# A change to a kernel

A Trainium2 kernel in raw Bass. Each change is traced through the code before it is run; then its result is given, and at the end why.

## The inputs

From the reference program:

~~~python
D_MODEL = 1024
BATCH = 1
SEQ = 256
DEPTH = 2
N_A_LAYERS = DEPTH // 2
N_B_LAYERS = DEPTH - N_A_LAYERS
LRU_WIDTH = 1280
LRU_BLOCK = 256
LRU_HEADS = LRU_WIDTH // LRU_BLOCK
CONV_WIDTH = 4
LRU_C = 8.0
N_HEADS = 8
N_KV_HEADS = 4
HEAD_DIM = 128
KV_GROUP = N_HEADS // N_KV_HEADS
MOBA_BLOCK = 256
MOBA_TOPK = 3
Q_CHUNK = 16
REL_BUCKETS = 32
REL_MAX_DIST = 128
D_FF = -(-8 * D_MODEL // (3 * 256)) * 256
RMS_EPS = 1e-6
NEG_INF = -1e30
N_META = 16
CHUNK = 128
PAD = CHUNK - N_META
EPS = 1e-6
CONV_A_WIDTH = D_MODEL
CONV_A_K = 3
SSD_HEAD_DIM = 64
SSD_HEADS = D_MODEL // SSD_HEAD_DIM
SSD_INNER = SSD_HEADS * SSD_HEAD_DIM
SSD_GROUPS = 4
SSD_STATE = 128
SSD_CONV_K = 4
SSD_CONV_DIM = SSD_INNER + 2 * SSD_GROUPS * SSD_STATE
RET_HEADS = 4
RET_QK_DIM = 256
RET_V_DIM = D_MODEL // RET_HEADS
RET_WIDTH = RET_HEADS * RET_V_DIM
ROPE_BASE = 10000.0
SB_HEADS = 8
SB_HEAD_DIM = D_MODEL // SB_HEADS
SB_WIDTH = SB_HEADS * SB_HEAD_DIM
N_BRANCH = 4
BRANCH_WIDTH = D_MODEL
def setup_inputs(seed=0):
    out = dict(first_inputs(seed))
    for name, value in second_inputs(seed + 1).items():
        if name != "x":
            out[name + "_2"] = value
    return out
def setup_inputs(seed=0):
    import zlib
    import numpy as np
    out = dict(_drawn_inputs(seed))
    spreads = {}
    factors = {'norm_mix': 4.208,
     'norm_ffn': 3.295,
     'lru_b_gates': 8.0,
     'kv_mod_b': 3.901,
     'kv_norm': 8.0,
     'ssd_conv_b_2': 2.855,
     'ssd_norm_2': 3.995,
     'norm_ffn_post_2': 3.164}
    for name, (base, spread) in spreads.items():
        noise = np.random.default_rng([zlib.crc32(name.encode()), seed]).standard_normal(out[name].shape)
        drawn = base * np.exp(spread * noise) if base else spread * noise
        out[name] = __import__('jax').numpy.asarray(drawn.astype(out[name].dtype))
    for name, factor in factors.items():
        out[name] = (out[name] * factor).astype(out[name].dtype)
    return out
~~~

## The kernel

This version passes the check below. Parts that the changes do not touch are left out, as marked.

~~~python
from collections import namedtuple
from contextlib import ExitStack
import numpy as np
import concourse.bass as bass
from concourse import mybir
F32 = mybir.dt.float32
F32R = mybir.dt.float32r
ALU = mybir.AluOpType
ACT = mybir.ActivationFunctionType
AX = mybir.AxisListType
P = 128
D = 1024
SEQ = 256
META = 16
TOK = META + SEQ
# ... lines 16 to 18 left out
FF = 2816
FT = FF // P
EPS = 1e-6
BANKS = 4
NS = 8
HI_AHEAD = 6
LO_AHEAD = 5
KB = 8
KEYS = ((0, 128), (128, 128), (256, 16))
SEG = ((0, 0, 272), (272, 128, 144), (416, 256, 16))
PACK = 432
MOD_SECTIONS = 14
MOD_TILES = MOD_SECTIONS * DT8
MOD_FIRST = 2 * DT8
# ... lines 33 to 38 left out
for _name, _w in PARAMS:
    PCOL[_name] = _n
    _n += _w
PCOLS = _n
CONSTS = [("ident", 128), ("suffix", 128), ("incl", PACK), ("strict", PACK), ("decay", 4 * PACK),
          ("cos", TOK), ("sin", TOK)]
CCOL, _n = {}, 0
for _name, _w in CONSTS:
    CCOL[_name] = _n
    _n += _w
CCOLS = _n
BIASW = 384
# ... lines 51 to 60 stand in the diff
        self.count = {s: self.units for s in SIGNALS.get(kind, ())}
        if raw and kind in ("act", "vtok"):
            self.count["gated"] = raw
        if raw and kind == "glu":
            self.count["gated"] = self.count["joined"] = raw // 2
    def order(self):
        if self.kind in ("merge", "merge_split"):
            return [(t, 0) for t in (0, 2, 4, 6, 1, 3, 5, 7)] + \
                [(4 * i + j, 0) for i in range(2, self.n // 4) for j in (0, 2, 1, 3)]
        if len(self.parts) > 1:
            return [(4 * i + j, q) for i in range(self.n // 4) for q in range(len(self.parts)) for j in range(4)]
        return [(t, 0) for t in range(self.n)]
    def groups(self):
        if self.kind in ("merge", "merge_split"):
            return [[x] for x in self.seq[:4]] + [self.seq[4:6], self.seq[6:8]] + [[x] for x in self.seq[8:]]
        return [self.seq[:self.lead]] + [[x] for x in self.seq[self.lead:]]
SHIFT = {"mix0": 0, "ffn0": 24, "kv": 48, "mix1": 64, "ffn1": 88}
RAW_AT = {4: (0, 1), 5: (2, 3), 6: (4,), 7: (5, 6)}
SIGNALS = {"conv_split": ("mixed", "high", "low"), "conv_silu": ("mixed", "high"), "vtok": ("turned", "copied"),
           "glu": ("high", "low"), "conv_gate": ("high", "low"), "merge_split": ("mixed", "high", "low"),
           "rotate": ("mixed",)}
def plan():
    seq = dict(off=META, T=SEQ)
    ph = [Phase("lru_x", "conv_split", 10, lead=4, mods=8, **seq), Phase("lru_gates", "gates", 10, "XC", (4,), mods=6, **seq),
# ... lines 85 to 97 stand in the diff
               Phase(f"up_a{l}", "merge", 16, "HY", l=l, **tail),
               Phase(f"dt{l}", "dt", 1, l=l), Phase(f"s_x{l}", "conv_silu", 8, l=l),
               Phase(f"s_bc{l}", "conv_silu", 8, l=l, t0=8), Phase(f"s_z{l}", "act", 8, l=l),
               Phase(f"r_q{l}", "rotate", 8, l=l), Phase(f"r_k{l}", "rotate", 8, l=l),
               Phase(f"up_b{l}", "merge", 16, "HB", l=l, **tail),
               Phase(f"r_v{l}", "vtok", 8, l=l), Phase(f"r_g{l}", "act", 8, l=l),
               Phase(f"up_c{l}", "merge", 16, "HY", l=l, **tail),
               Phase(f"b_v{l}", "vtok", 8, l=l), Phase(f"b_kq{l}", "act", 16, l=l),
               Phase(f"up_d{l}", "merge_split", 16, "HY", l=l, **tail),
               Phase(f"mix_out{l}", "act", 8, "M", l=l, norm=f"post{l}", lead=4, **tail),
               Phase(f"ffn_up{2 + l}", "glu", 44, l=l, lead=4, raw=44, raw_of=f"fpre{l}", raw_rhs="H", **tail),
               Phase(f"ffn_down{2 + l}", "act", 8, "F", (8, 8, 6), l=l, norm=f"fpost{l}", **tail)]
    count = {s: 0 for s in ("mixed", "high", "low", "turned", "copied", "gated", "joined")}
    used, first, g = [0] * BANKS, 0, 0
    for p in ph:
# ... lines 113 to 116 left out
        tiles = list(dict.fromkeys(t for t, _ in p.order()))
        p.bank, p.use = [0] * p.n, [0] * p.n
        for i, t in enumerate(tiles):
            p.bank[t] = b = (first + i) % BANKS
# ... lines 121 to 123 left out
        first = (first + p.n + p.n % 2) % BANKS
        p.seq = []
        for t, q in p.order():
            p.seq.append(Chunk(g, t, q, sum(p.parts[:q]), p.parts[q], q == len(p.parts) - 1, g % NS, g // NS))
            g += 1
        m = len(p.seq)
        if p.kind == "resid":
            m = [x.g for x in p.seq if x.t == 4][-1] - p.seq[0].g
        p.mods_at = [(i + 1) * p.mods // m - i * p.mods // m if i < m else 0 for i in range(len(p.seq))]
    at = MOD_FIRST
    for p in ph:
        p.mod_tiles = []
        for n in p.mods_at:
            p.mod_tiles.append(list(range(at, at + n)))
            at += n
    assert at == MOD_TILES, at
    return ph
class Own:
# ... lines 142 to 146 left out
    def wait(self, ins=None, back=0):
        if ins is not None:
            self.mark(ins)
        self.eng.wait_ge(self.sem, self.n - back)
def flat(buf, t, off, n):
    if len(buf.shape) == 2:
        pitch = 384 if buf.shape[1] == 8 * 384 else TOK
        at = t * pitch + off
        return buf[:, at:at + n]
    return buf[:, t, off:off + n]
def col(buf, c):
    return buf[:, c:c + 1]
def two_layer_pair(nc, a, out):
# ... lines 160 to 162 left out
    with ctx:
        base = nc.sbuf_base + 31 & ~31
        top = [base]
        def place(name, shape, dt=F32, at=None):
            size = int(np.prod(shape[1:])) * 4
            if at is None:
                at = top[0]
                top[0] = at + (size + 31 & ~31)
            assert at + size <= nc.sbuf_usable_end, (name, at + size - nc.sbuf_usable_end)
            return nc.alloc_sbuf_tensor_at(name, shape, dt, offset=at)
        raw_at = top[0]
        raw = place("raw", [P, NS, KB * P])
        w_lo = place("w_lo", [P, NS, KB * P], F32R, at=raw_at)
        w_hi = place("w_hi", [P, NS, KB * P], F32R)
# ... lines 177 to 182 left out
        BT = place("bias_t", [P, 8, SEQ], at=m_at)
        M2 = place("lru_m2", [P, LT - 2, SEQ], at=m_at)
        OH = place("onehot", [32, BIASW], at=m_at)
        RB = place("rel_bias", [32, 8], at=m_at + 4 * BIASW)
        BR = place("bias_row", [8, BIASW], at=m_at + 8 * BIASW)
        CI = place("conv_in", [P, BANKS, TOK + 4])
        CO = place("conv_out", [P, BANKS, TOK])
        ACS = place("acs", [16, TOK])
        RSTD = place("rstd", [P, TOK])
        PV = place("params", [P, PCOLS])
        CS = place("consts", [P, CCOLS])
        ONES = place("ones", [P, P])
        MOD = place("mod", [P, MOD_TILES])
        MACC = place("mod_acc", [P, MOD_TILES])
        SM = place("small", [P, 224])
# ... lines 198 to 204 stand in the diff
        META8, SUM2 = tiles("meta_scaled", [P, DT8, META], 46), tiles("sum2", [P, TOK], 47)
        MW8 = place("mod_raw_first", [P, MOD_FIRST, D], at=region)
        MW = tiles("mod_raw", [P, MOD_RING, D], 50)
        CBC = place("silu_c", [P, D], at=region + (50 * TOK * 4 + 31 & ~31) + MOD_RING * D * 4)
        XCh, XCl = tiles("xc_hi", [P, LT, TOK], 0, F32R), tiles("xc_lo", [P, LT, TOK], LT, F32R)
        YB, XC = tiles("y_branch", [P, LT, SEQ], 20), tiles("xc", [P, LT, SEQ], 30)
        LA = tiles("lru_a", [P, LT, SEQ], 40)
        Yh, Yl = tiles("y_hi", [P, DT8, TOK], 0, F32R), tiles("y_lo", [P, DT8, TOK], 8, F32R)
        AK, AQ = tiles("a_k", [P, 4, SEQ], 16), tiles("a_q", [P, 8, SEQ], 20)
        AV = tiles("a_v", [P, 2, 512], 28)
        AL, APT = tiles("a_logits", [P, 2, 384], 32), tiles("a_probs_t", [P, 2, 384], 35)
        U = tiles("u", [P, DT8, TOK + 2], 16)
        XS, BC, Z = tiles("s_xs", [P, 8, TOK], 16), tiles("s_bc", [P, 8 * TOK], 24), tiles("s_z", [P, 8, TOK], 32)
        XT = tiles("s_xdt", [P, 3, D], 40)
        CB = tiles("s_cb", [P, 4, PACK], 0)
        SE = tiles("s_decay", [P, 3, PACK], 6.4)
        SQ, SR = tiles("s_squares", [P, 2, TOK], 11.3), tiles("s_roots", [P, 2, TOK], 13.4)
        YBh, YBl = tiles("yb_hi", [P, DT8, TOK], 16, F32R), tiles("yb_lo", [P, DT8, TOK], 32, F32R)
        AB = tiles("acs_rows", [P, 8, TOK], 24)
        SD = tiles("s_dt", [16, 7, TOK], 6.4)
        RSQ, RRT = tiles("r_squares", [P, 8, TOK], 43.2), tiles("r_roots", [P, 4, TOK], 39.2)
        RQ, RK = tiles("r_q", [P, 8 * TOK], 51.3), tiles("r_k", [P, 8 * TOK + P - 16], 59.3)
        RV, RG, RP = tiles("r_v", [P, 3, D], 16), tiles("r_g", [P, 8, TOK], 28), tiles("r_p", [P, 2, PACK], 36)
        BK, BV, BQ = tiles("b_k", [P, 8 * 384], 16), tiles("b_v", [P, 3, D], 28), tiles("b_q", [P, 8 * TOK], 40)
        ZS, SA, SS, SW = (tiles(n, [P, 2, PACK], 48 + 4 * i) for i, n in enumerate(("b_z", "b_a", "b_s", "b_w")))
        Mh, Ml = tiles("m_hi", [P, DT8, TOK], 16, F32R), tiles("m_lo", [P, DT8, TOK], 24, F32R)
        bank = [ctx.enter_context(nc.psum_tensor(f"stream{i}", [P, 512], F32)) for i in range(BANKS)]
        B = [ctx.enter_context(nc.psum_tensor(f"side{i}", [P, 512], F32)) for i in range(4)]
        def sem(name):
            return ctx.enter_context(nc.semaphore(name))
# ... lines 235 to 259 left out
        stat_no = {n: i for i, n in enumerate(["mix0", "ffn0", "kv", "ffn1", "pre0", "post0", "fpre0", "fpost0", "pre1",
                                               "post1", "fpre1", "fpost1"])}
        raw_first, at = {}, 0
        for n in ("ffn0", "kv", "ffn1", "pre0", "fpre0", "pre1", "fpre1"):
            raw_first[n] = at + (n in SHIFT or n == "pre0")
            at = raw_first[n] + DT8
# ... lines 266 to 287 left out
        def make_low(eng, g):
# ... lines 289 to 292 left out
            eng.tensor_tensor(w_lo[:, x.slot, 0:x.kb * P], raw[:, x.slot, 0:x.kb * P],
                              w_hi[:, x.slot, 0:x.kb * P].bitcast(F32), ALU.subtract).then_inc(lo_ready, 1)
        block = ctx.enter_context(nc.Block())
        @block.sync
        def _(sp):
# ... lines 298 to 304 left out
            def load(p, x):
# ... lines 306 to 308 left out
                sp.dma_start(raw[:, x.slot, 0:x.kb * P], src[:, x.at * P:(x.at + x.kb) * P])\
                    .then_inc(raw_ready[x.slot], 16)
            sp.dma_start(CBC[:, :], a["c"].to_broadcast([P, D])).then_inc(loaded["c"], 16)
            sp.dma_start(PV[:, :], a["params"]).then_inc(loaded["params"], 16)
            sp.dma_start(MOD[:, :], a["mod_b"]).then_inc(loaded["mod_b"], 16)
# ... lines 314 to 323 left out
            for p, x in chunks_all[4:]:
# ... lines 325 to 329 left out
                if p.name.startswith("s_bc") and x is p.seq[4]:
# ... lines 331 to 334 left out
                if p.name.startswith("r_q") and x is p.seq[7]:
                    sp.wait_ge(side["cb_done"], 4 * (p.l + 1))
                    sp.dma_start(AB[:, :, :], acs_rows[p.l][8:16].unsqueeze(0).to_broadcast([P, 8, TOK])).then_inc(side["acs_high"], 16)
                if p.name == "lru_x" and x is p.seq[-1]:
                    sp.wait_ge(side["bias_row"], 1)
                    sp.dma_start(bias_rows, BR[:, :].unsqueeze(1).to_broadcast([8, P, BIASW])).then_inc(side["bias_out"], 16)
                if p.name == "ffn_up0" and x is p.seq[12]:
# ... lines 342 to 353 left out
        def _(pool):
            own = Own(pool, pool_own)
            def add_up(sem_, first, src, total, off, n, done):
                for k in range(1, DT8):
                    pool.wait_ge(sem_, first + k + 1)
                    before = src[:, 0, off:off + n] if k == 1 else total[:, 0:n]
                    ins = pool.tensor_tensor(total[:, 0:n], before, src[:, k, off:off + n], ALU.add)
                    if k < DT8 - 1:
                        own.wait(ins)
                    else:
                        ins.then_inc(done, 1)
            for p in ph:
                if p.name == "ffn_down1":
                    pool.wait_ge(squares2, 1)
                    add_up(squares2, 1, M, SUM2, 0, TOK, squares2_added)
                if p.name.startswith("mix_out"):
                    add_up(squares, 8 * stat_no[f"fpre{p.l}"], S8, SUM1, p.off, p.T, squares_added)
                if p.name == "ffn_down2":
                    add_up(squares, 8 * stat_no["pre1"], S8, SUM1, 0, TOK, squares_added)
        @block.tensor
        def _(pe):
            def three(ps, x, wcol, rhs, k, off, n, first, last):
                W = slice(wcol * P, (wcol + 1) * P)
# ... lines 377 to 382 stand in the diff
                pe.wait_ge(bank_free[s], p.use[t])
                if t % 2 == 0:
                    pe.wait_ge(sig["low"], by["lru_x"].base["low"] + t + 2)
                for g in range(2):
                    for k in range(2):
                        last = three(bank[s][:, g * SEQ:(g + 1) * SEQ], x, 2 * g + k, rhs_of["XC"],
                                     2 * (t // 2) + k, 0, SEQ, k == 0, k == 1)
                last.then_inc(chunk_done, 1)
            def group(p, xs, ready, seen, beside=None):
                for x in xs:
                    pe.wait_ge(lo_ready, x.g + 1)
                    if x.part == 0:
                        pe.wait_ge(bank_free[p.bank[x.t]], p.use[x.t])
                off = 0 if p.rhs == "XC" else p.off
                merge = p.kind in ("merge", "merge_split")
                for k in range(max(x.kb for x in xs)):
                    if beside is not None and k in beside:
                        beside[k]()
                    for x in xs:
                        if k >= x.kb:
                            continue
                        raw = x.t < p.raw
                        if raw:
                            if k + 1 > seen[1]:
                                seen[1] = k + 1
                                pe.wait_ge(raw_lo, raw_first[p.raw_of] + k + 1)
                        elif ready is not None and (not merge or x.t % 2) and x.at + k + 1 > seen[0]:
                            seen[0] = x.at + k + 1
# ... lines 411 to 418 stand in the diff
                s = p.bank[t]
                b = B[t % 2]
                if p.raw:
                    pe.wait_ge(sig["gated"], p.base["gated"] + t + 1)
                else:
                    pe.wait_ge(bank_free[s], p.use[t] + 1)
                pe.wait_ge(sig["copied"], p.base["copied"] + t + 1)
                keys = KEYS if p.T == TOK else KEYS[:2]
                for i, (q, n) in enumerate(keys):
                    last = pe.transpose(b[0:n, i * P:(i + 1) * P], CO[:, s, q:q + n], ident)
                last.then_inc(sig["turned"], 1)
            def sum_up(name, n):
                pe.wait_ge(squares_added, stat_no[name])
                last = pe.matmul(B[0][:, 0:n], ONES[:, :], SUM1[:, 0:n], start=True, stop=True)
                if name == "pre0":
                    last = pe.matmul(B[1][:, 0:TOK], ONES[:, :], SUM2[:, 0:TOK], start=True, stop=True)
                last.then_inc(sum_done, 1)
            def attention():
# ... lines 437 to 442 left out
                def turn_probs(h):
# ... lines 444 to 446 left out
                    for i in range(3):
                        last = pe.transpose(B[2][:, i * P:(i + 1) * P], AL[:, h % 2, i * P:(i + 1) * P], ident)
                    last.then_inc(side["att_t"], 1)
                def values(h):
# ... lines 451 to 453 left out
                    v = slice(h // 2 * P, (h // 2 + 1) * P)
# ... lines 455 to 457 left out
                def head(i):
                    if 2 <= i <= 9:
                        turn_probs(i - 2)
                    if i < 8:
                        pe.wait_ge(bank_free[by["q"].bank[i]], by["q"].use[i] + 1)
# ... lines 463 to 468 left out
            def packed_scores(b, key, kt, q, qt, tiles=1, pitch=TOK):
                for n, (c, q0, w) in enumerate(SEG):
                    for i in range(tiles):
                        at = pitch * (kt + i) + n * P
                        last = pe.matmul(b[:, c:c + w], key[:, at:at + P], q[:, TOK * (qt + i) + q0:TOK * (qt + i) + q0 + w],
                                         start=i == 0, stop=i == tiles - 1)
                return last
            def weighted(b, v, vcols, w):
                for n, (c, q0, m) in enumerate(SEG):
                    last = pe.matmul(b[:, q0:q0 + m], v[:, n, vcols], w[:, c:c + m], start=n == 0, stop=n == 2)
                return last
            def state_space(l):
                def turn_steps():
                    pe.wait_ge(side["dt_acs"], l + 1)
                    for i in range(2):
                        for n, (q, w) in enumerate(KEYS):
                            src = SD[0:16, 6, q:q + w] if i == 0 else ACS[0:16, q:q + w]
                            last = pe.transpose(B[0][0:w, 48 * i + 16 * n:48 * i + 16 * n + 16], src, CS[0:16, 0:16])
                    last.then_inc(side["dt_turned"], 1)
                def turn_x(m):
# ... lines 489 to 495 left out
                    for j in range(4):
                        last = pe.transpose(B[1 + m % 3][0:w, j * P:(j + 1) * P], XS[:, 4 * half + j, q:q + w], ident)
                    last.then_inc(side["x_turned"], 1)
# ... lines 499 to 512 left out
                def outputs(h):
# ... lines 514 to 516 left out
                    weighted(B[h % 3], XT, slice(h // 2 * P, h // 2 * P + P), SE[:, h % 3]).then_inc(side["head_y"], 1)
# ... lines 518 to 532 left out
            def retention(l):
# ... lines 534 to 540 left out
                def outputs(h):
                    pe.wait_ge(side["v_centered"], 4 * l + h + 1)
                    pe.wait_ge(side["ret_p"], 4 * l + h + 1)
                    for e in range(2):
# ... lines 545 to 547 left out
                        weighted(B[2 + e], RV, slice(t * P, (t + 1) * P), RP[:, h % 2]).then_inc(side["ret_y"], 1)
# ... lines 549 to 563 left out
            def stick_breaking(l):
                p = by[f"b_kq{l}"]
                pe.wait_ge(sig["copied"], by[f"b_v{l}"].end["copied"] + 2)
                def scores(h):
                    for t in (2 * h, 2 * h + 1):
                        pe.wait_ge(bank_free[p.bank[t]], p.use[t] + 1)
# ... lines 570 to 585 left out
                def outputs(h):
# ... lines 587 to 589 left out
                    weighted(B[3], BV, slice(h * P, (h + 1) * P), SW[:, h % 2]).then_inc(side["sb_o"], 1)
# ... lines 591 to 599 left out
            def run(name, ready=None, beside=None, inside=None):
                p = by[name]
                seen = [0, 0]
                for i, xs in enumerate(p.groups()):
                    if p.kind == "gates":
                        gates(p, xs[0])
                    else:
                        first = i == 0 and p.raw and p.kind != "vtok"
# ... lines 608 to 627 left out
            for k in range(DT8):
                pe.wait_ge(squares, k + 1)
                last = pe.matmul(B[0][:, 0:SEQ], ONES[:, :], S8[:, k, META:], start=k == 0, stop=k == DT8 - 1)
            last.then_inc(sum_done, 1)
# ... lines 632 to 663 left out
        def _(act):
            own = Own(act, act_own)
            table_set = [None]
            def make_high(g):
# ... lines 668 to 670 left out
                act.wait_ge(raw_ready[x.slot], 16 * (x.gen + 1))
                act.copy(w_hi[:, x.slot, 0:x.kb * P], raw[:, x.slot, 0:x.kb * P]).then_inc(hi_ready, 1)
# ... lines 673 to 684 left out
            def tile(p, x):
# ... lines 686 to 692 left out
                if p.kind in ("conv_split", "conv_silu"):
                    act.wait_ge(chunk_done, done)
                    act.copy(CI[:, s, 3:3 + p.T], bank[s][:, 0:p.T]).then_inc(bank_free[s], 1)
                    if p.kind == "conv_silu":
                        act.wait_ge(bank_free[s], free)
                        act.wait_ge(sig["high"], p.base["high"] + t - 3)
                        act.activation(CO[:, s, 0:p.T], CI[:, s, 0:p.T], ACT.Identity,
                                       bias=col(PV, PCOL["ssd_conv_b"] + 16 * p.l + p.t0 + t),
                                       scale=col(PV, PCOL["ssd_conv_w"] + 64 * p.l + p.t0 + t)).then_inc(tapped, 1)
# ... lines 702 to 712 left out
                elif p.kind == "vtok":
# ... lines 714 to 717 left out
                    act.copy(CO[:, s, 0:p.T], bank[s][:, 0:p.T]).then_inc(bank_free[s], 1)
# ... lines 719 to 722 left out
                elif p.kind == "act":
# ... lines 724 to 730 left out
                    if p.norm:
                        act.activation(flat(S8, t, off, p.T), bank[s][:, 0:p.T], ACT.Square).then_inc(squares, 1)
# ... lines 733 to 739 left out
                if p.kind == "glu" and t < p.raw:
# ... lines 741 to 745 left out
                    else:
                        cut()
                        act.wait_ge(sig["joined"], p.base["joined"] + t // 2 + 1)
                        act.copy(flat(Fh, t // 2, p.off, p.T), CO[:, s - 1, 0:p.T]).then_inc(sig["high"], 1)
# ... lines 750 to 752 left out
                if p.kind in ("glu", "merge", "merge_split") and t % 2 == 0:
                    func = {"glu": ACT.Silu}.get(p.kind, ACT.Sigmoid)
                    act.wait_ge(chunk_done, done)
                    if merge and t >= 8:
                        act.wait_ge(bank_free[p.bank[t - 7]], p.use[t - 7] + 1)
                    if p.name.startswith("up_a") and t == 0:
                        act.wait_ge(sig["low"], by[f"a_b{p.l}"].end["low"])
                    act.activation(CI[:, c, 3:3 + p.T], bank[s][:, 0:p.T], func).then_inc(bank_free[s], 1)
                if p.kind in ("glu", "merge", "merge_split") and t % 2:
# ... lines 762 to 764 left out
                    if p.kind == "glu":
                        act.copy(flat(Fh, q, p.off, p.T), CO[:, c, 0:p.T]).then_inc(sig["high"], 1)
# ... lines 767 to 796 left out
                if p.kind == "resid":
# ... lines 798 to 804 left out
                    if p.norm == "pre0":
                        act.activation(M[:, t, META:], X[:, t, META:], ACT.Square,
                                       scale=col(PV, PCOL["final_norm"] + t)).then_inc(squares2, 1)
                    return
                cut()
            def raw_meta():
                act.wait_ge(scale_ready, scale_no["pre0"] + 1)
# ... lines 812 to 842 left out
            def inverse_root(src, dst, scale, ready, no, done):
                act.wait_ge(ready, no)
                own.wait(act.activation(dst, src, ACT.Ln, bias=SM[:, EPSC:EPSC + 1], scale=scale))
# ... lines 846 to 849 left out
            def root_twice():
                log_exp()
                act.wait_ge(sum_done, stat_no["pre0"] + 1)
                act.activation(RSTD[:, 0:META], B[1][:, 0:META], ACT.Ln, bias=SM[:, EPSC:EPSC + 1], scale=1.0 / D)
                own.wait(act.activation(RSTD[:, META:], B[1][:, META:TOK], ACT.Ln, bias=SM[:, EPSQ:EPSQ + 1], scale=1.0 / D))
                act.activation(RSTD[:, :], RSTD[:, :], ACT.Exp, scale=-0.5).then_inc(rstd_ready, 1)
                inverse_root(B[0][:, 0:SEQ], R1[:, :], 1.0 / D, sum_done, stat_no["pre0"] + 1, root1_ready)
            def high_h(name, k, off, n, dst):
# ... lines 858 to 860 left out
                else:
                    act.activation(dst[:, k, off:off + n], S8[:, k, off:off + n], ACT.Identity,
                                   bias=MOD[:, SHIFT[name] + k:SHIFT[name] + k + 1]).then_inc(h_hi, 1)
# ... lines 864 to 868 left out
            def softplus(z, u, ln, w, no):
                log_exp()
                if no > 1:
                    d = by[f"dt{no - 2}"]
                    act.wait_ge(bank_free[d.bank[0]], d.use[0] + 1)
                own.wait(act.activation(u, z, ACT.Abs))
# ... lines 875 to 886 left out
            def input_factor(t):
                act.wait_ge(side["gate_m2"], t + 1)
                m = M2[:, t, :] if t < 8 else CO[:, t - 8, 0:SEQ]
                own.wait(act.activation(m, m, ACT.Ln, bias=SM[:, EPSC + 1:EPSC + 2]))
# ... lines 891 to 917 left out
            def state_space(l):
                def head(i):
                    if i < 16:
# ... lines 921 to 931 left out
                        own.wait(ins)
# ... lines 933 to 967 left out
            def stick_breaking(l):
                log_exp()
                def soft(h):
# ... lines 971 to 977 left out
                    own.wait(act.activation(SA[:, b, :], SA[:, b, :], ACT.Exp, scale=-1.0))
# ... lines 979 to 1068 left out
        def _(dve):
            own = Own(dve, vec_own)
            tt, ts, stt = dve.tensor_tensor, dve.tensor_scalar, dve.scalar_tensor_tensor
            def low(dst, src, high):
                return tt(dst, src, high.bitcast(F32), ALU.subtract)
            def mod_tile(m):
# ... lines 1075 to 1082 left out
                stt(w, w, 1.0, CBC[:, :], ALU.mult, ALU.mult, accum_out=MACC[:, m:m + 1]).then_inc(mod_done, 1)
                if m % DT8 == DT8 - 1 and m >= MOD_FIRST:
                    mod_section(m // DT8, 1)
            def mod_section(j, n):
                dve.wait_ge(mod_done, DT8 * (j + n))
                c = slice(DT8 * j, DT8 * (j + n))
                own.wait(tt(MOD[:, c], MACC[:, c], MOD[:, c], ALU.add))
            resid_gate = {"lru_out": 16, "ffn_down0": 40, "attn_out": 80, "ffn_down1": 104}
# ... lines 1091 to 1093 left out
            def tile(p, x, mods):
                t, s = x.t, p.bank[x.t]
                done, T = x.g + 1, p.T
                def cut():
                    make_low(dve, x.g + LO_AHEAD)
                    for m in mods:
                        mod_tile(m)
                if not x.final:
                    cut()
                    return
                if t < p.raw:
                    out_of_root(p, x)
                if p.kind in ("conv_split", "conv_silu"):
                    at = t + p.t0
# ... lines 1108 to 1110 left out
                    if p.kind == "conv_split":
                        own.wait(ts(CO[:, s, 0:T], CI[:, s, 0:T], col(PV, w0 + at), col(PV, b0 + at), ALU.mult, ALU.add))
                    else:
                        dve.wait_ge(tapped, 16 * p.l + p.t0 + t + 1)
                    for j in range(1, 4):
                        dst = flat(XC, t, 0, T) if p.kind == "conv_split" and j == 3 else CO[:, s, 0:T]
                        ins = stt(dst, CI[:, s, j:j + T], col(PV, w0 + names[2] * j + at), CO[:, s, 0:T],
                                  ALU.mult, ALU.add)
                        if j < 3:
                            own.wait(ins)
# ... lines 1121 to 1125 left out
                        if t == p.n - 1:
                            low_conv(p, t)
                    return
                if p.kind == "vtok":
                    cut()
                    if t:
                        take_values(p, t - 1)
                    if t == p.n - 1:
                        take_values(p, t)
                    return
                if p.kind == "resid":
                    for k in RAW_AT.get(t, ()):
# ... lines 1138 to 1143 stand in the diff
                c4 = q % BANKS if p.kind in ("merge", "merge_split") else p.bank[t - t % 2]
                if p.kind in ("glu", "merge", "merge_split") and t % 2 and t >= p.raw:
                    dve.wait_ge(chunk_done, done)
                    dve.wait_ge(bank_free[p.bank[t - 1]], p.use[t - 1] + 1)
                    f = CI[:, c4, 3:3 + T]
                    if p.name in ("up_a0", "up_a1"):
                        dst = flat(M, q, p.off, T)
                    else:
                        dst = CO[:, c4, 0:T]
                    tt(dst, f, bank[s][:, 0:T], ALU.mult).then_inc(bank_free[s], 1)
                    if p.kind in ("merge", "merge_split") and not p.name.startswith("up_a"):
                        dve.wait_ge(bank_free[s], p.use[t] + 1)
                        m = flat(M, q, p.off, T)
                        if p.kind == "merge":
                            tt(m, m, dst, ALU.add).then_inc(merged, 1)
                        else:
                            tt(dst, m, dst, ALU.add).then_inc(sig["mixed"], 1)
                if p.kind == "conv_gate":
                    w0 = PCOL["conv_a"] + 24 * p.l
                    own.wait(ts(CO[:, s, 0:T], flat(U, t, 0, T), col(PV, w0 + t), None, ALU.mult))
                    for j in (1, 2):
                        own.wait(stt(CO[:, s, 0:T], flat(U, t, j, T), col(PV, w0 + 8 * j + t), CO[:, s, 0:T],
                                     ALU.mult, ALU.add))
                    dve.wait_ge(chunk_done, done)
                    tt(CI[:, s, 3:3 + T], CO[:, s, 0:T], bank[s][:, 0:T], ALU.mult).then_inc(bank_free[s], 1)
# ... lines 1169 to 1172 left out
                if p.kind == "rotate" and t % 2:
                    e = s - 1
                    dve.wait_ge(chunk_done, done)
                    p1, p2 = bank[e][:, 0:T], bank[s][:, 0:T]
# ... lines 1177 to 1184 left out
                    tt(flat(dst, 2 * q + 1, 0, T), t3, t4, ALU.add).then_inc(sig["mixed"], 1)
# ... lines 1186 to 1188 left out
                if p.norm and t == p.n - 1:
                    if p.kind == "resid":
                        raw_low(p.norm, t, META, SEQ)
# ... lines 1192 to 1196 left out
                if p.norm and t > 1:
# ... lines 1198 to 1202 left out
            def add_squares(p, t):
                dve.wait_ge(squares, 8 * stat_no[p.norm] + t + 1)
# ... lines 1205 to 1207 left out
                if t < DT8 - 1:
                    own.wait(ins)
                elif p.norm != "pre0":
                    ins.then_inc(squares_added, 1)
                else:
                    own.wait(ins)
                    dve.wait_ge(squares2_added, 1)
                    stt(SUM2[:, META:], total, EPS, SUM2[:, META:], ALU.mult, ALU.add).then_inc(squares_added, 1)
            def raw_meta():
# ... lines 1217 to 1221 left out
                dve.wait_ge(raw_hi, raw_first["pre0"])
# ... lines 1223 to 1236 left out
            def out_of_root(p, x):
                t, s, T = x.t, p.bank[x.t], p.T
                if t == 0:
                    dve.wait_ge(rstd_ready, stat_no[p.raw_of] + 1)
                dve.wait_ge(chunk_done, x.g + 1)
                ps, root = bank[s][:, p.lead_in:p.lead_in + T], RSTD[:, 0:T]
# ... lines 1243 to 1248 left out
                tt(dst, ps, root, ALU.mult).then_inc(bank_free[s], 1)
                if p.kind in ("glu", "cx") and t % 2:
# ... lines 1251 to 1256 left out
                    if p.lead_in:
                        stt(CO[:, s - 1, 0:T], dst, SM[:, c:c + 1], f, ALU.add, ALU.mult).then_inc(sig["joined"], 1)
                    else:
                        tt(CO[:, s - 1, 0:T], dst, f, ALU.mult).then_inc(sig["joined"], 1)
            def take_values(p, t):
# ... lines 1262 to 1268 left out
                if V is RV and t % 2:
# ... lines 1270 to 1272 left out
                    own.wait(dve.tensor_reduce(m, v, AX.X, ALU.add))
# ... lines 1274 to 1288 left out
            def low_h(name, k, off, n, hi, lo):
                dve.wait_ge(h_hi, 8 * split_no[name] + k + 1)
                if name in SHIFT:
                    c = SHIFT[name] + k
                    stt(lo[:, k, off:off + n], S8[:, k, off:off + n], MOD[:, c:c + 1], hi[:, k, off:off + n].bitcast(F32),
                        ALU.add, ALU.subtract).then_inc(h_lo, 1)
                else:
                    low(lo[:, k, 0:off + n], S8[:, k, 0:off + n], hi[:, k, 0:off + n]).then_inc(h_lo, 1)
            def mod_scale(name, g):
                c = SHIFT[name] + 8
                own.wait(stt(SM[:, GS:GS + 8], MOD[:, c:c + 8], 1.0, PV[:, g:g + 8], ALU.add, ALU.mult))
            def new_x(name, raw, off, n):
                dve.wait_ge(rstd_ready, stat_no[name] + 1)
                for k in range(DT8 + 2):
                    if k < DT8:
                        own.mark(tt(S8[:, k, off:off + n], M[:, k, off:off + n], RSTD[:, 0:n], ALU.mult))
                    if 1 <= k <= DT8:
                        own.wait(back=1 if k < DT8 else 0)
                        xk = X[:, k - 1, off:off + n]
                        tt(xk, xk, S8[:, k - 1, off:off + n], ALU.add).then_inc(x_new, 1)
# ... lines 1309 to 1313 left out
            def softplus(z, u, ln, w, d, tmp, dst, no):
                dve.wait_ge(sp_u, no)
                ts(w, u, 1.0, None, ALU.add).then_inc(sp_w, 1)
                dve.wait_ge(sp_w, no)
                own.wait(ts(d, w, -1.0, None, ALU.add))
                own.wait(ts(tmp, d, 1e-30, None, ALU.max))
                own.wait(dve.reciprocal(tmp, tmp))
                own.wait(tt(tmp, tmp, u, ALU.mult))
                dve.wait_ge(sp_ln, no)
                own.wait(tt(tmp, tmp, ln, ALU.mult))
                own.wait(stt(d, d, 0.0, u, ALU.is_equal, ALU.mult))
                own.wait(tt(tmp, tmp, d, ALU.add))
                own.wait(stt(dst, z, 0.0, tmp, ALU.max, ALU.add))
            def recurrence_beside(name):
                def decay(t):
# ... lines 1329 to 1331 left out
                    own.wait(tt(a2, LA[:, t, :], LA[:, t, :], ALU.mult))
                    stt(m, a2, 1.0, m, ALU.add, ALU.mult).then_inc(side["gate_m2"], 1)
# ... lines 1334 to 1344 left out
            def scan(t):
                dve.wait_ge(side["gate_sqrt"], t + 1)
                m = M2[:, t, :] if t < 8 else CO[:, t - 8, 0:SEQ]
                own.wait(tt(XC[:, t, :], XC[:, t, :], m, ALU.mult))
                own.wait(dve.tensor_tensor_scan(XC[:, t, :], LA[:, t, :], XC[:, t, :], 0.0, ALU.mult, ALU.add))
# ... lines 1350 to 1352 left out
            def attention():
                dve.wait_ge(loaded["bias"], 16)
                def logits(h):
# ... lines 1356 to 1360 left out
                    own.wait(stt(AL[:, b, P:], B[b][:, P:384], P ** -0.5, BT[:, h, :], ALU.mult, ALU.add))
                    m = SM[:, AMX + 2 * b:AMX + 2 * b + 2]
                    dve.tensor_reduce(m[:, 0:1], AL[:, b, 0:P], AX.X, ALU.max)
                    own.wait(dve.tensor_reduce(m[:, 1:2], AL[:, b, P:], AX.X, ALU.max))
                    ts(m, m, -1.0, None, ALU.mult).then_inc(side["att_max"], 1)
                def probs(h):
# ... lines 1367 to 1369 left out
                    own.wait(dve.reciprocal(sm, sm))
# ... lines 1371 to 1384 left out
            def step_sizes(l):
                softplus(SD[:, 0, :], SD[:, 1, :], SD[:, 2, :], SD[:, 3, :], SD[:, 4, :], SD[:, 5, :], SD[:, 6, :], 2 + l)
                own.wait(ts(SD[:, 5, :], SD[:, 6, :], SM[0:16, EA + l:EA + l + 1], -1.0, ALU.mult, ALU.mult))
                dve.tensor_tensor_scan(ACS[:, :], ONES[0:16, 0:1].to_broadcast([16, TOK]), SD[:, 5, :], 0.0,
                                       ALU.mult, ALU.add).then_inc(side["dt_acs"], 1)
            def state_space(l):
# ... lines 1391 to 1433 left out
                def add_group(g):
                    dve.wait_ge(side["y_squared"], 4 * l + g + 1)
                    tt(SQ[:, 0, :], SQ[:, 0, :], SQ[:, 1, :], ALU.add).then_inc(side["y_sq"], 1)
# ... lines 1437 to 1464 left out
            def retention(l):
# ... lines 1466 to 1472 left out
                def gate(h):
                    dve.wait_ge(side["ret_copy"], 8 * l + 2 * h + 2)
                    tt(RSQ[:, 2 * h, :], RSQ[:, 2 * h, :], RSQ[:, 2 * h + 1, :], ALU.add).then_inc(side["y_sq"], 1)
                    for t in (2 * h, 2 * h + 1):
                        dve.wait_ge(bank_free[p.bank[t]], p.use[t] + 1)
# ... lines 1478 to 1486 left out
                own.wait()
# ... lines 1488 to 1494 left out
            def stick_breaking(l):
                def head(i):
                    n8 = 8 * l + i
                    if i < 8:
# ... lines 1499 to 1502 left out
                        own.wait(stt(SS[:, b, :], ZS[:, b, :], 0.0, SA[:, b, :], ALU.max, ALU.add))
                        tt(SS[:, b, :], SS[:, b, :], strict, ALU.mult).then_inc(side["sb_sp"], 1)
                    if 1 <= i <= 8:
# ... lines 1506 to 1509 left out
                        own.wait(tt(SW[:, b, :], ZS[:, b, :], B[2][:, 0:PACK], ALU.subtract))
# ... lines 1511 to 1548 left out
            own.wait(ts(SM[:, SPT:SPT + LT], SM[:, DTT + 16:DTT + 16 + LT], 8.0, None, ALU.mult))
            dve.wait_ge(side["bias_sum"], 1)
            own.wait(dve.tensor_copy(BR[:, :], B[1][0:8, 0:BIASW]))
# ... lines 1552 to 1568 left out
            dve.wait_ge(rstd_ready, stat_no["kv"] + 1)
# ... lines 1570 to 1581 left out
            def beside_cx(l):
                def first(t):
# ... lines 1584 to 1594 left out
            for l in range(2):
# ... lines 1596 to 1599 left out
                own.wait()
# ... lines 1601 to 1628 left out
def chunks(w, kb=8):
# ... lines 1630 to 1634 left out
def constants():
# ... lines 1636 to 1639 left out
    for (c, q0, w), (k0, kn) in zip(SEG, KEYS):
# ... lines 1641 to 1643 left out
        for h in range(4):
            at = CCOL["decay"] + h * PACK + c
# ... lines 1646 to 1659 left out
def layout(i):
# ... lines 1661 to 1685 left out
    kv = chunks(f["w_kv"])
# ... lines 1687 to 1691 left out
    for l in range(2):
        w, at = f["w_in_2"][l], [0]
# ... lines 1694 to 1723 left out
~~~

## The check

Each version is built for the chip and then run in the instruction-level simulator with its race detector on. The run must end, and the outputs must be finite and agree with the reference within bounds. A version can fail by a data race, a semaphore race, a deadlock, NaN or inf, wrong values, a read of memory that it has not written, or a refusal by the build. The simulator fills memory that was never written with NaN and refuses most reads of bytes that still belong to an earlier tile.

## Change 1, to the kernel above

~~~diff
--- before.py
+++ after.py
@@ -51,10 +51,11 @@
 Chunk = namedtuple("Chunk", "g t part at kb final slot gen")
 class Phase:
     def __init__(self, name, kind, n, rhs="H", parts=(8,), off=0, T=TOK, l=0, t0=0, norm=None, lead=1, mods=0,
-                 raw=0, raw_of=None, raw_rhs=None):
+                 raw=0, raw_of=None, raw_rhs=None, wide=False):
         self.name, self.kind, self.n, self.parts, self.rhs = name, kind, n, parts, rhs
         self.off, self.T, self.l, self.t0, self.norm, self.lead, self.mods = off, T, l, t0, norm, lead, mods
         self.raw, self.raw_of, self.raw_rhs = raw, raw_of, raw_rhs
+        self.wide = wide
         self.lead_in = 2 if raw_of in SHIFT else 0
         pair = kind in ("glu", "cx", "merge", "merge_split", "rotate")
         self.units = n // 2 if pair else n
@@ -85,13 +86,13 @@
           Phase("lru_y", "act", 10, **seq),
           Phase("lru_out", "resid", 8, "XC", (5, 5), norm="ffn0", mods=10, **seq),
           Phase("ffn_up0", "glu", 44, lead=4, mods=34, raw=4, raw_of="ffn0", raw_rhs="RA", **seq),
-          Phase("ffn_down0", "resid", 8, "F", (8, 8, 6), norm="kv", mods=18, **seq),
+          Phase("ffn_down0", "resid", 8, "F", (8, 8, 6), norm="kv", mods=18, wide=True, **seq),
           Phase("kv_k", "act", 4, lead=4, raw=4, raw_of="kv", raw_rhs="H", **seq),
           Phase("kv_v", "vtok", 4, raw=4, raw_of="kv", raw_rhs="H", **seq),
           Phase("q", "act", 8, "Y", mods=8, **seq),
           Phase("attn_out", "resid", 8, norm="ffn1", lead=4, mods=4, **seq),
           Phase("ffn_up1", "glu", 44, lead=4, mods=8, raw=4, raw_of="ffn1", raw_rhs="RA", **seq),
-          Phase("ffn_down1", "resid", 8, "F", (8, 8, 6), norm="pre0", **seq)]
+          Phase("ffn_down1", "resid", 8, "F", (8, 8, 6), norm="pre0", wide=True, **seq)]
     for l in range(2):
         tail = seq if l else {}
         ph += [Phase(f"a_cx{l}", "cx", 16, l=l, lead=4, raw=16, raw_of=f"pre{l}", raw_rhs="RB"), Phase(f"a_b{l}", "conv_gate", 8, l=l),
@@ -198,7 +199,8 @@
         region = top[0]
         def tiles(name, shape, tile, dt=F32):
             return place(name, shape, dt, at=region + (int(tile * TOK) * 4 + 31 & ~31))
-        Fh, Fl = tiles("f_hi", [P, FT, TOK], 0, F32R), tiles("f_lo", [P, FT, TOK], FT, F32R)
+        FF2 = tiles("f_both", [P, 2, FT, TOK], 0, F32R)
+        Fh, Fl = FF2[:, 0], FF2[:, 1]
         RAh, RAl = tiles("ra_hi", [P, DT8, TOK], 28, F32R), tiles("ra_lo", [P, DT8, TOK], 36, F32R)
         RBh, RBl = tiles("rb_hi", [P, DT8, TOK], 48, F32R), tiles("rb_lo", [P, DT8, TOK], 56, F32R)
         R1, SUM1 = tiles("rstd_final", [P, SEQ], 44), tiles("sum1", [P, TOK], 45)
@@ -377,6 +379,10 @@
                 pe.matmul(ps, w_hi[:, x.slot, W], rhs[0][:, k, off:off + n], start=first, stop=False)
                 pe.matmul(ps, w_hi[:, x.slot, W], rhs[1][:, k, off:off + n], start=False, stop=False)
                 return pe.matmul(ps, w_lo[:, x.slot, W], rhs[0][:, k, off:off + n], start=False, stop=last)
+            def wide(ps, x, wcol, k, off, n, first, last):
+                W = slice(wcol * P, (wcol + 1) * P)
+                pe.matmul(ps, w_hi[:, x.slot, W], FF2[:, :, k, off:off + n], start=first, stop=False)
+                return pe.matmul(ps[:, 0:n], w_lo[:, x.slot, W], Fh[:, k, off:off + n], start=False, stop=last)
             def gates(p, x):
                 s, t = p.bank[x.t], x.t
                 pe.wait_ge(lo_ready, x.g + 1)
@@ -411,8 +417,12 @@
                             pe.wait_ge(ready[0], ready[1] + seen[0])
                         rhs = rhs_of[p.rhs[x.t % 2] if merge else p.raw_rhs if raw else p.rhs]
                         more = p.lead_in if raw else 0
-                        last = three(bank[p.bank[x.t]][:, 0:p.T + more], x, k, rhs, x.at + k, off - more, p.T + more,
-                                     x.part == 0 and k == 0, x.final and k == x.kb - 1)
+                        if p.wide:
+                            last = wide(bank[p.bank[x.t]][:, :], x, k, x.at + k, off, p.T, x.part == 0 and k == 0,
+                                        x.final and k == x.kb - 1)
+                        else:
+                            last = three(bank[p.bank[x.t]][:, 0:p.T + more], x, k, rhs, x.at + k, off - more, p.T + more,
+                                         x.part == 0 and k == 0, x.final and k == x.kb - 1)
                         if k == x.kb - 1:
                             last.then_inc(chunk_done, 1)
             def turn(p, t):
@@ -1138,6 +1148,8 @@
                         raw_low(p.norm, k, META, SEQ)
                     dve.wait_ge(chunk_done, done)
                     xr = flat(X, t, META, SEQ)
+                    if p.wide:
+                        own.wait(stt(xr, bank[s][:, SEQ:], col(MOD, resid_gate[p.name] + t), xr, ALU.mult, ALU.add))
                     stt(xr, bank[s][:, 0:SEQ], col(MOD, resid_gate[p.name] + t), xr, ALU.mult, ALU.add)\
                         .then_inc(bank_free[s], 1)
                 q = t // 2
~~~

### Trace

1. Hunks in order.
- `Phase.__init__` gains `wide=False` and `self.wide`.
- `ffn_down0` and `ffn_down1` (kind `resid`, rhs "F", parts (8, 8, 6), `off=16`, `T=256`) get `wide=True`.
- `Fh`, `Fl` become views `FF2[:, 0]`, `FF2[:, 1]` of one float32r tensor `f_both`, shape [128, 2, 22, 272], at tile 0.
- New `wide()` on TensorE: two matmuls per k, writing `bank[...]`, reading `w_hi`, `w_lo`, `FF2`, `Fh`.
- `group()` calls `wide` with `bank[p.bank[x.t]][:, :]` for those phases; `chunk_done` stays on the last matmul.
- VectorE `tile()`, `resid` branch: an added `stt` reads `bank[s][:, SEQ:]`, updates `xr`, and is waited on through `own`.

2. Does `Fl` move? `FT = 2816 // 128 = 22`. The old `Fh` stood at `region + 0` and spanned 22·272·4 = 23,936 bytes. The old `Fl` stood at `int(22 * 272) * 4 = 23,936`, which is 748·32, so the rounding added nothing. `FF2` spans 47,872 bytes and `FF2[:, 1]` starts at element 5984, byte 23,936. Both halves keep their bytes, the end stays at tile 44 where `R1` starts, and the space total is unchanged.

3. Do the views index as before? `FF2[:, 0]` has shape [128, 22, 272], so `flat()` takes `return buf[:, t, off:off + n]`. In `three()`, `rhs[0][:, k, off:off + n]` addresses the same elements. The dtype stays F32R. Writers such as `act.copy(flat(Fh, q, p.off, p.T), CO[:, c, 0:p.T])` now write under the name `f_both`, and every reader goes through that name. The definition of `rhs_of` and the writer of `Fl` are left out.

4. Are the new operands legal? `FF2[:, :, k, off:off + n]` is [128, 2, 256] with steps 5984 and 1. Dim 0 steps one row of 11,968 elements, and 5984 stays inside the partition. The Trainium skill, SBUF — State Buffer, says that later dims are element steps along the partition and that a step of 32768 fails at code generation; 5984 is far below that. The largest element read is 5984 + 21·272 + 271 = 11,967, the last one of the row. The moving size is 2·256 = 512 and the output `bank[:, :]` is 512 fp32 values, exactly one 2 KiB bank, which is the limit for one matmul. The output is [128, 512] against a [128, 2, 256] input. The counts agree; whether the builder compares shapes dim by dim, the Trainium skill does not say. `ps[:, 0:n]` slices an access pattern to [128, 256] against `Fh[:, k, 16:272]`, also 256.

5. Accumulation by hand, tile t of `ffn_down0`. `order()` with three parts yields (0..3, part 0), (0..3, part 1), (0..3, part 2), then tiles 4..7 in the same way. Four tiles are open at once, each in its own bank `(first + i) % 4`, so no two groups share a bank. With `lead=1`, every group holds one chunk.
- Part 0, k = 0: `first` is true. The wide matmul writes columns 0..255 = hi·Fh[0] and columns 256..511 = hi·Fl[0]. The Trainium skill, PSUM — Partial Sum Buffer, states that a start matmul clears the written-bits of its bank and sets them on the columns it writes, here all 512. The second matmul, `start=False`, adds lo·Fh[0] to columns 0..255.
- Part 1, k = 3: `x.at + k = 8 + 3 = 11`, both matmuls add.
- Part 2, k = 5: `x.at + k = 16 + 5 = 21`, `last` is true, and `stop=True` goes on the narrow matmul.
The result is A = Σ(hi·Fh + lo·Fh) in columns 0..255 and B = Σ hi·Fl in columns 256..511. A + B holds the three terms of `three()`.

6. Does the upper half lack a stop? The final matmul with `stop=last` covers columns 0..255 only, while every write to 256..511 has `stop=False`. The same PSUM page reports that the last flag acts like no flag on the chip. The data in 256..511 is therefore complete after the last wide matmul. The group in that bank is still closed by a stop before any read. How the simulator books a stop on part of a bank is not stated.

7. Is `Fl[k]` ready when the wide matmul reads it? The wait `pe.wait_ge(ready[0], ready[1] + seen[0])` stands before all matmuls of that k. It preceded the old second matmul, which read `rhs[1][:, k, ...]`, with no wait between the first and the second. The new read covers the same bytes, columns 16..271 of tile k, after the same wait. `raw` is false since `p.raw = 0`, so `more = 0` and `off = 16` match the old call. Columns 0..15, not written by the `seq` phases, are skipped by the slice in both halves.

8. May TensorE write columns 256..511 while an earlier reader is busy there? `pe.wait_ge(bank_free[p.bank[x.t]], p.use[x.t])` runs at `x.part == 0`, before the first write, and `bank_free` is counted per bank. Earlier users already read above column 256 (`gates` fills both halves, raw `glu` tiles reach column 257). For tiles 4..7 the earlier user is tile t−4 of the same phase, treated in step 9.

9. The added VectorE instruction and its neighbours. It follows `dve.wait_ge(chunk_done, done)`, with `done = x.g + 1` of the final chunk. `chunk_done` is attached to the narrow matmul; matmuls complete in program order according to the Trainium skill, TensorE: Matmul & The Clock Gate, so the last wide matmul has finished too. The new `stt` has one PSUM tensor input [128, 256], one SBUF input `xr` [128, 256] and an SBUF pointer scalar, all from partition 0. It writes `xr`, and the next `stt` reads `xr`; `own.wait(...)` marks the first and waits for its completion, which closes that read-after-write. `bank_free[s]` rises once per tile, on the second `stt`, which cannot start before the first is done. Both bank reads are thus covered and the count is unchanged.

10. Values and other users of `X`. After both instructions, x + g·B + g·A = x + g·(A + B), differing only in fp32 rounding. `resid_gate` holds both names (40 and 104), so columns 40..47 and 104..111 are read, as the next line does. The first write of `xr` moves one instruction earlier, with no wait between the two positions except `own`, so it sits behind the same earlier waits. ScalarE's `Square` of `X[:, t, META:]` has its wait left out; a `bank_free` count would still mark the final value. `Own.mark` is left out; `wait` uses `self.n - back` with `back=0`, a relative count. The only printed `back=1` is in `new_x`, whose loop has no new mark inside.

11. Weighing. Addresses, the `chunk_done` and `bank_free` counts and bank ownership are unchanged, and the arithmetic is the same sum split over two halves of a bank. No fault follows from the printed lines. The remaining doubts are a builder objection to the [128, 2, 256] moving operand and the bookkeeping of the partial stop. The riskiest new access is the read of `bank[s][:, SEQ:]` with its update of `xr`, closed by `dve.wait_ge(chunk_done, done)` before it and `own.wait(...)` around it. The version is expected to pass.

Verdict before the run: it passes the check (chance of passing: 82 in 100).

### Result

The version passed the check. It also gave the right result on a Trainium2 chip.

## Why change 1 passed

A near version read memory that it had not written, or went out of bounds:

~~~text
RuntimeError: Attempt to read data for sbuf tensor f_both_74 (id: 31) accessed memory that's potentially conflicting with
  - f_hi_72 (line 173, 
~~~

From that version to this one:

~~~diff
--- before.py
+++ after.py
@@ -200,7 +200,6 @@
         def tiles(name, shape, tile, dt=F32):
             return place(name, shape, dt, at=region + (int(tile * TOK) * 4 + 31 & ~31))
-        Fh, Fl = tiles("f_hi", [P, FT, TOK], 0, F32R), tiles("f_lo", [P, FT, TOK], FT, F32R)
-        assert FT * TOK * 4 % 32 == 0
         FF2 = tiles("f_both", [P, 2, FT, TOK], 0, F32R)
+        Fh, Fl = FF2[:, 0], FF2[:, 1]
         RAh, RAl = tiles("ra_hi", [P, DT8, TOK], 28, F32R), tiles("ra_lo", [P, DT8, TOK], 36, F32R)
         RBh, RBl = tiles("rb_hi", [P, DT8, TOK], 48, F32R), tiles("rb_lo", [P, DT8, TOK], 56, F32R)
~~~

The change most easily breaks where `wide()` reads `FF2[:, :, k, off:off + n]`, an operand taken from the new tensor `f_both`. The line `Fh, Fl = FF2[:, 0], FF2[:, 1]` keeps it right: writers such as `act.copy(flat(Fh, q, p.off, p.T), CO[:, c, 0:p.T])` store under the name that the matmul reads.

The near version kept `f_hi` and `f_lo` as tensors of their own and laid `f_both` over the same 47,872 bytes (2·22·272·4). The copies went through `Fh`, so the bytes belonged to `f_hi`. The message names that pair: a read of `f_both_74` in conflict with `f_hi_72`. The read is likely the first matmul of `wide()`; the message names no instruction. The rule comes from the check and the message, not from a skill page: most reads of bytes that still belong to another tensor are refused, this matmul operand's among them, even at equal addresses. The addresses coincide in both versions, so the near version would likely have read the right values on a chip (not run).

The other risks close in the code. The output is 2·256 = 512 fp32 columns, one bank. `start=first` covers all 512 columns. `own.wait(...)` orders the two updates of `xr`, and `bank_free[s]` rises only on the second.

The trace in hindsight. The forecast was right. Step 3 decided it: writers "now write under the name `f_both`", the point on which the near version failed. Steps 5 and 9 closed the accumulation and the two updates of `xr`. The result settles both doubts of step 11: the build accepts the [128, 2, 256] moving operand against a [128, 512] output, and the stop on columns 0..255 alone gave right values in the simulator and on the chip. Steps 3, 7 and 10 rested on left-out lines: `rhs_of` and the writer of `Fl`, the `ready` pair given to `ffn_down0` and `ffn_down1`, the wait before ScalarE's `Square`, and `Own.mark`.

To carry over. When a change lays one tensor over the bytes of two older ones so that a single operand spans both, check that the old names become views of the new tensor. For most reads, the bytes must then have been last stored under the name that the new read uses; equal addresses alone did not satisfy the simulator.
